# A change to a kernel

A Trainium2 kernel in raw Bass. Each change is traced through the code before it is run; then its result is given, and at the end why.

## The inputs

From the reference program:

~~~python
D_MODEL = 2048
BATCH = 1
SEQ = 512
DEPTH = 1
DEC_BATCH = 8
DEC_SEQ = 1
PAST_LEN = 256
PAGE_SIZE = 128
HEAD_DIM = 128
N_HEADS = D_MODEL // 256
N_KV = N_HEADS // 4
GQA_R = N_HEADS // N_KV
D_NSA = N_HEADS * HEAD_DIM
D_GM = D_MODEL // 2
SGU_GROUPS = D_GM // 128
SGU_GW = D_GM // SGU_GROUPS
CHUNK = 128
CMP_LEN = 32
CMP_STRIDE = 16
SEL_LEN = 64
N_SEL = 16
WINDOW = 512
N_BUCKETS = 32
MAX_DIST = 128
D_FF = 4 * D_MODEL
QBLOCK = 128
EPS = 1e-6
NEG = -1e30
FORCE = 1e6
N_IN = 2 * D_GM + D_NSA + 3 * 2 * N_KV * HEAD_DIM + 3 * N_HEADS + 2 * D_MODEL
kernel_name = 'hybrid_gmlp_nsa_decode_step'
_drawn_inputs = setup_inputs
def setup_inputs(seed: int = 0) -> dict:
    key = jax.random.key(seed)
    ks = jax.random.split(key, 32)
    n_pages = PAST_LEN // PAGE_SIZE
    n_pool = (5 * DEC_BATCH * n_pages) // 4
    win_buf = min(WINDOW, PAST_LEN)
    nrm = lambda k, shape, scale: jax.random.normal(k, shape, jnp.float32) * scale
    gain = lambda k, shape: 1.0 + 0.02 * jax.random.normal(k, shape, jnp.float32)
    page_table = jax.random.permutation(ks[0], n_pool)[:DEC_BATCH * n_pages]
    page_table = page_table.reshape(DEC_BATCH, n_pages).astype(jnp.int32)
    return {
        'x_prompt': nrm(ks[1], (BATCH, SEQ, D_MODEL), 1.0),
        'x_sample': nrm(ks[2], (DEC_BATCH, DEC_SEQ, D_MODEL), 1.0),
        'cache_cmp_kv': nrm(ks[3], (DEPTH, n_pool, PAGE_SIZE, 2, N_KV, HEAD_DIM), 1.0),
        'cache_sel_kv': nrm(ks[4], (DEPTH, n_pool, PAGE_SIZE, 2, N_KV, HEAD_DIM), 1.0),
        'state_win_kv': nrm(ks[5], (DEPTH, DEC_BATCH, win_buf, 2, N_KV, HEAD_DIM), 1.0),
        'page_table': page_table,
        'rel_bias': nrm(ks[6], (N_BUCKETS, N_HEADS), 0.5),
        'g_mix_norm': gain(ks[7], (DEPTH, D_MODEL)),
        'w_in': nrm(ks[8], (DEPTH, D_MODEL, N_IN), D_MODEL ** -0.5),
        'g_sgu': gain(ks[9], (DEPTH, D_GM)),
        'w_sgu': nrm(ks[10], (DEPTH, SGU_GROUPS, CHUNK, CHUNK), 0.5 * CHUNK ** -0.5),
        'b_sgu': 1.0 + nrm(ks[11], (DEPTH, SGU_GROUPS, CHUNK), 0.1),
        'g_q': gain(ks[12], (DEPTH, HEAD_DIM)),
        'g_k': gain(ks[13], (DEPTH, 3, HEAD_DIM)),
        'pos_cmp_k': nrm(ks[14], (DEPTH, CMP_LEN, HEAD_DIM), 0.1),
        'w_cmp_k': nrm(ks[15], (DEPTH, CMP_LEN, HEAD_DIM, HEAD_DIM), (CMP_LEN * HEAD_DIM) ** -0.5),
        'pos_cmp_v': nrm(ks[16], (DEPTH, CMP_LEN, HEAD_DIM), 0.1),
        'w_cmp_v': nrm(ks[17], (DEPTH, CMP_LEN, HEAD_DIM, HEAD_DIM), (CMP_LEN * HEAD_DIM) ** -0.5),
        'w_proj_gmlp': nrm(ks[18], (DEPTH, D_GM, D_MODEL), D_GM ** -0.5),
        'w_proj_nsa': nrm(ks[19], (DEPTH, D_NSA, D_MODEL), D_NSA ** -0.5),
        'w_out': nrm(ks[20], (DEPTH, D_MODEL, D_MODEL), D_MODEL ** -0.5),
        'g_mlp_norm': gain(ks[21], (DEPTH, D_MODEL)),
        'w_up': nrm(ks[22], (DEPTH, D_MODEL, D_FF), D_MODEL ** -0.5),
        'w_down': nrm(ks[23], (DEPTH, D_FF, D_MODEL), D_FF ** -0.5),
    }
def setup_inputs(seed=0):
    import zlib
    import numpy as np
    out = dict(_drawn_inputs(seed))
    spreads = {}
    factors = {'g_mix_norm': 2.73,
     'g_sgu': 2.832,
     'g_q': 8.0,
     'g_k': 8.0,
     'pos_cmp_k': 8.0,
     'g_mlp_norm': 3.158}
    for name, (base, spread) in spreads.items():
        noise = np.random.default_rng([zlib.crc32(name.encode()), seed]).standard_normal(out[name].shape)
        drawn = base * np.exp(spread * noise) if base else spread * noise
        out[name] = jnp.asarray(drawn.astype(out[name].dtype))
    for name, factor in factors.items():
        out[name] = (out[name] * factor).astype(out[name].dtype)
    return out
~~~

## The kernel

This version passes the check below. Parts that the changes do not touch are left out, as marked.

~~~python
from contextlib import ExitStack, contextmanager
import numpy as np
import concourse.bass as bass
from concourse import mybir
F32 = mybir.dt.float32
F32R = mybir.dt.float32r
I32 = mybir.dt.int32
ALU = mybir.AluOpType
ACT = mybir.ActivationFunctionType
P = 128
D_MODEL, SEQ, DEC, PAST, PAGE = 2048, 512, 8, 256, 128
HD, NH, NKV, REP = 128, 8, 2, 4
D_GM, GRP, D_FF = 1024, 8, 8192
# ... lines 14 to 18 left out
TOK = SEQ + DEC
HT = TOK // 2
KT = D_MODEL // P
CH = 4
CK = KT // CH
CW = CK * P
MB = D_MODEL // P
NCH = SEQ // P
NPG = PAST // PAGE
U_CMP, U_KV, U_Q, U_VU, U_GATE = 0, 4, 12, 20, 36
U_PROJ = U_GATE + 2 * MB
U_OUT = U_PROJ + MB
U_FF = U_OUT + MB
FG = D_FF // D_MODEL
# ... lines 33 to 38 left out
W_USED = W_ALL
# ... lines 40 to 44 left out
class Steps:
    def __init__(self, eng, sem):
        self.eng, self.sem, self.n, self.local = eng, sem, 0, 0
    def did(self, ins):
        ins.then_inc(self.sem, 1)
        self.local += 1
        self.n = self.n + 1
        self.eng.wait_ge(self.sem, self.n)
    @contextmanager
    def loop(self, first, last, per):
        with self.eng.Fori(first, last) as i:
            before, start = self.local, self.n
            self.n = start + (i - first) * per
            yield i
            assert self.local - before == per, (self.local - before, per)
        self.local = before + per * (last - first)
        self.n = start + per * (last - first)
def build(nc, t):
    with ExitStack() as ctx:
        def sem(name):
            return ctx.enter_context(nc.semaphore(name))
# ... lines 66 to 69 left out
        def at(name, shape, offset, dt=F32):
            assert offset % 32 == 0, name
            size = 4 * int(np.prod(shape[1:]))
            assert offset + size <= nc.sbuf_usable_end, (name, offset + size - nc.sbuf_usable_end)
            return nc.alloc_sbuf_tensor_at(name, shape, dt, offset=offset)
# ... lines 75 to 82 left out
        a_hi = new("a_hi", [P, KT, TOK], F32R)
        a_lo = new("a_lo", [P, KT, TOK], F32R)
        ones = new("ones", [P, P])
# ... lines 86 to 88 left out
        na = new("na", [P, TOK])
        nr = new("nr", [P, TOK])
        nq = new("nq", [P, TOK])
        rstd = new("rstd", [P, TOK])
# ... lines 93 to 98 left out
        g_qs = gains[:, 44:45]
# ... lines 100 to 116 left out
        q_t = new("q_t", [P, NH, TOK])
# ... lines 118 to 120 left out
        vc_t = new("vc_t", [P, NKV, W_USED])
# ... lines 122 to 126 left out
        x_raw = at("x_raw", [P, KT, TOK], r1)
        u_t = at("u_t", [P, GRP, TOK], r1)
        v_t = at("v_t", [P, GRP, TOK], r1 + 4 * GRP * TOK)
# ... lines 130 to 137 left out
        r2 = top[0]
        w_cmp = new("w_cmp", [P, 2, CJ, HD])
        pages = new("pages", [P, 2, NPG, 512])
        r2_end = top[0]
        stage = at("stage", [P, 4, 512], r2 + 8192)
# ... lines 143 to 148 stand in the diff
        pt_win = at("pt_win", [P, NCH, P], r2 + 10240)
        pt_cmp = at("pt_cmp", [32, P], r2 + 12288)
        r3 = top[0]
        sq = new("sq", [P, TOK])
        acc_v = new("acc_v", [P, TOK])
# ... lines 154 to 159 left out
        toep = new("toep", [P, SEQ])
        q_h = new("q_h", [P, SEQ])
# ... lines 162 to 167 left out
        b_hi = at("b_hi", [P, KT, TOK], zone, F32R)
        b_lo = at("b_lo", [P, KT, TOK], zone + 4 * KT * TOK, F32R)
# ... lines 170 to 175 left out
        aux = nc.alloc_psum_tensor("aux", [P, 4, 512], F32)
        rel_d = dram("rel_d", [NH, NREL])
        toep_d = dram("toep_d", [NH, P, SEQ])
# ... lines 179 to 185 left out
        a_ready = sem("a_ready")
        b_ready = sem("b_ready")
        act_hi = sem("act_hi")
        act_src = sem("act_src")
        x_loaded = [sem(f"x_loaded{n}") for n in range(CH)]
        gains_loaded = sem("gains_loaded")
# ... lines 192 to 197 stand in the diff
        norm_base = sem("norm_base")
        norm_guess = sem("norm_guess")
        z_made = mm_read
        z_read = sem("z_read")
# ... lines 202 to 207 left out
        rel_stored, toep_stored = sem("rel_stored"), sem("toep_stored")
        toep_loaded = sem("toep_loaded")
# ... lines 210 to 215 left out
        kc_made, vc_made = sem("kc_made"), sem("vc_made")
# ... lines 217 to 229 left out
        smp_static = sem("smp_static")
# ... lines 231 to 233 left out
        q_copied, v_copied = sem("q_copied"), sem("v_copied")
        scored, s_max, s_exp, probs = sem("scored"), sem("s_max"), sem("s_exp"), sem("probs")
# ... lines 236 to 243 left out
        dve_step, act_step, pool_step = sem("dve_step"), sem("act_step"), sem("pool_step")
# ... lines 245 to 253 left out
        def straight(n):
            return (n // 2, n % 2)
# ... lines 256 to 261 left out
        def mm_use(u):
            return num(u)
# ... lines 264 to 279 stand in the diff
        CONSTS = 16 * 3
        N_NORM_K, N_NORM_C, N_NORM_V, N_NORM_X2 = 1, 9, 14, 15
        def n_norm_q(h):
            return 5 + h + (1 if h >= NH // 2 else 0)
# ... lines 284 to 302 left out
        def _(pe):
            def unit(u, ah, al, ready, need, hooks=(), before=None, projections=False,
                     first_hook=None):
# ... lines 306 to 308 left out
                for c in range(CH):
# ... lines 310 to 315 left out
                    else:
                        v = u[1]
                        if c == 0 and not (type(n) is int and n < 2):
                            pe.wait_ge(mm_read, before(u) if before else mm_use(u) - 1)
                    first = c % 2 == 0 if projections else c == 0
                    final = c % 2 == 1 if projections else c == CH - 1
                    for k in range(CK):
                        kt = CK * c + k
# ... lines 324 to 332 left out
            def norm_sum(n, src=None, made=None):
                src = sq if src is None else src
                pe.wait_ge(*(made or (squared, n)))
                pe.wait_ge(norm_base, n)
                for h in range(2):
                    last = pe.matmul(aux[:, h, 0:HT], ones[:, :], src[:, h * HT:(h + 1) * HT],
                                     start=True, stop=True)
                last.then_inc(summed, 1)
            def turn_v(j):
                def go():
                    pe.wait_ge(z_made, U_KV + 2 * j + 2)
                    pe.wait_ge(v_row_made, j)
                    pe.wait_ge(page_read, 4 * j + 4)
                    for k in range(NCH):
                        last = pe.transpose(aux[:, 2, k * P:(k + 1) * P], z[:, 1, k * P:(k + 1) * P], ident[:, :])
                    last.then_inc(v_turned, 1)
                return go
            def turn_pages(b):
                def go():
                    p = b % 2
                    pe.wait_ge(page_loaded[p], 16 * NPG * (b // 2 + 1))
                    pe.wait_ge(v_row_made, b // 2)
                    pe.wait_ge(page_read, NPG * b)
                    for g in range(NPG):
                        for q in range(4):
                            last = pe.transpose(aux[:, 2 + g, q * P:(q + 1) * P],
                                                pages[:, p, g, q * P:(q + 1) * P], ident[:, :])
                        last.then_inc(page_turned, 1)
                return go
            x_need = lambda c: CK * (c + 1)
            def rel_row_sums():
                pe.wait_ge(consts_loaded, CONSTS)
# ... lines 365 to 378 stand in the diff
            pe.wait_ge(rel_done, 1)
            for j in range(4):
                unit(straight(U_KV + 2 * j), a_hi, a_lo, a_ready, x_need,
# ... lines 382 to 384 left out
            def compress(n):
                def go():
                    kv, part = divmod(n, CMP_LEN // CJ)
                    if n == 0:
                        pe.wait_ge(page_read, NPG * DEC)
# ... lines 390 to 402 left out
            def gate_sums():
                pe.wait_ge(wg_split, 1)
                pe.wait_ge(page_read, NPG * DEC)
# ... lines 406 to 420 left out
            def key_windows_sum():
                pe.wait_ge(squared, N_NORM_C)
                pe.wait_ge(norm_base, N_NORM_C)
                pe.matmul(aux[:, 0, 0:NKV * W_USED], ones[:, :], sq[:, 0:NKV * W_USED], start=True, stop=True
                          ).then_inc(summed, 1)
            def turn_windows():
# ... lines 427 to 436 left out
            def smp_values(b):
                def go():
# ... lines 439 to 448 left out
            def smp_turn_keys(b):
                def go():
# ... lines 451 to 460 left out
            def smp_scores(b):
                def go():
# ... lines 463 to 477 left out
            def smp_turn_probs(b):
                def go():
# ... lines 480 to 489 left out
            def smp_attend(b):
                def go():
                    pe.wait_ge(smp_pmade, b + 1)
                    pe.wait_ge(values_loaded, 48 * b + 48)
                    for g in range(NKV):
# ... lines 495 to 499 left out
                        for br in range(2):
                            pe.matmul(o, v_new_r[0:1, 2 * br + g, :], cut(4 + br, 1), start=False, stop=False)
# ... lines 502 to 515 stand in the diff
            def scores(g, h, i):
                def go():
                    a = NCH * h + i
                    pe.wait_ge(q_copied, h + 1)
# ... lines 520 to 524 left out
                    pe.matmul(aux[:, 2, 0:seen(i)], qi, kc_t[:, g, 0:seen(i)], start=True, stop=True
                              ).then_inc(scored, 1)
                return go
            def turn_probs(g, h, i):
                def go():
                    pe.wait_ge(probs, NCH * h + i + 1)
                    for n, src in enumerate((p_s, p_w)):
                        for k in range(i + 1):
                            pe.transpose(aux[:, n, k * P:(k + 1) * P], src[:, k * P:(k + 1) * P], ident[:, :])
                    pe.transpose(aux[0:seen(i), 2, 0:P], p_c[:, 0:seen(i)], ident[:, :]).then_inc(p_turned, 1)
                return go
            def attend(g, h, i):
                def go():
                    pe.wait_ge(pt_sel_made, NCH * h + i + 1)
                    pe.wait_ge(pt_made, NCH * h + i + 1)
# ... lines 540 to 548 left out
            def turn_group(h):
                def go():
                    pe.wait_ge(v_copied, h + 1)
                    pe.wait_ge(b7_read, 6 * h + 2)
                    for k in range(NCH):
                        last = pe.transpose(aux[:, 3, k * P:(k + 1) * P], v_g[:, k * P:(k + 1) * P], ident[:, :])
                    last.then_inc(b7_made, 1)
                return go
            def mix_group(h):
                def go():
                    pe.wait_ge(w_masked, 1)
                    pe.wait_ge(b7_read, 6 * h + 4)
                    for k in range(NCH):
                        last = pe.matmul(aux[:, 3, k * P:(k + 1) * P], vr_g[:, k, :], wm[:, h, :],
                                         start=True, stop=True)
                    last.then_inc(b7_made, 1)
# ... lines 565 to 572 left out
            with pe.Fori(0, MB // 2) as i:
                for p in range(2):
                    unit((U_PROJ // 2 + i, p), a_hi, a_lo, a_ready, lambda c: KT + CK * (c + 1),
                         projections=True)
            late = lambda u: num(u) + MB - 1
# ... lines 578 to 593 stand in the diff
            run = act.activation
            def hi(u, c):
                n = num(u)
# ... lines 597 to 600 left out
                run(w_hi[:, c, :], raw(u, c), ACT.Copy).then_inc(hi_split, 1)
            def beside(u, jobs=(), first=None):
                if first:
                    first()
                for c in range(CH):
                    hi(after(u), c)
                    if c < len(jobs) and jobs[c]:
                        jobs[c]()
            def guess(n, w=TOK):
                act.wait_ge(norm_base, n + 1)
                steps.did(run(nr[:, 0:w], na[:, 0:w], ACT.Ln))
                steps.did(run(nr[:, 0:w], nr[:, 0:w], ACT.Exp, scale=-0.5))
                run(nq[:, 0:w], nr[:, 0:w], ACT.Square).then_inc(norm_guess, 1)
            act.dma_start(gains[:, 0:44], t["gains"]).then_inc(gains_loaded, 16)
            act.wait_ge(gains_loaded, 16)
            for c in range(CH):
                hi(straight(0), c)
# ... lines 618 to 626 stand in the diff
            def square(n, u, src):
                act.wait_ge(z_made, num(u) + 1)
                act.wait_ge(summed, n)
                run(sq[:, :], src, ACT.Square).then_inc(squared, 1)
# ... lines 631 to 645 left out
            def wg_hi():
                act.wait_ge(wg_loaded, 16)
                run(wg_parts[:, :, 0:N_GATE], wg_raw[:, :, :], ACT.Copy).then_inc(wg_hi_made, 1)
            def gates_tanh():
                act.wait_ge(gz_made, 1)
                run(gz[:, :, :], gz[:, :, :], ACT.Tanh, scale=0.5).then_inc(gz_tanh, 1)
            def square_windows():
                act.wait_ge(kc_made, 1)
                act.wait_ge(summed, N_NORM_C)
                run(sq[:, 0:NKV * W_USED], kc_t[:, :, :].rearrange("p g w -> p (g w)"), ACT.Square
                    ).then_inc(squared, 1)
            for h in range(NH):
                n = U_Q + h
                jobs = [None, (lambda: guess(n_norm_q(h - 1))) if h else (lambda: (wg_hi(), v_rows(3))), None, None]
# ... lines 660 to 665 left out
            def smp_exps(b):
                act.wait_ge(smp_max, b + 1)
                for n, w in enumerate((PAST + 1, PAST + 1, W_SAMPLE)):
                    last = run(sp[:, n, 0:w], sp[:, n, 0:w], ACT.Exp, bias=mn[0:NH, n:n + 1],
                               accum_out=ls[0:NH, GATE_OF[n]:GATE_OF[n] + 1])
                last.then_inc(smp_exp, 1)
            def smp_ks_in(b):
                act.wait_ge(smp_kturned, 2 * b + 1)
                run(ks_t[:, :, 0:PAST], aux[:, 0, :].rearrange("p (g k) -> p g k", g=NKV), ACT.Copy,
                    scale=g_k[:, 1:2]).then_inc(smp_ks, 1)
# ... lines 676 to 691 stand in the diff
                    last = run(x[:, 0:w], x[:, 0:w], ACT.Exp, bias=mn[:, n:n + 1],
                               accum_out=ls[:, GATE_OF[n]:GATE_OF[n] + 1])
                last.then_inc(s_exp, 1)
            def probs_out(a, i):
# ... lines 696 to 707 stand in the diff
                run(v_g[:, :], v_t[:, h, :], ACT.Copy).then_inc(v_copied, 1)
            def mixed(kt):
                act.wait_ge(chunk_done, CH * (U_PROJ - 1) + kt // CK + 1)
                src = u_t[:, kt, :] if kt < GRP else q_t[:, kt - GRP, :]
                run(a_hi[:, kt, :], src, ACT.Copy).then_inc(act_hi, 1)
# ... lines 713 to 723 stand in the diff
                        jobs[:2] = [lambda: load_bias(h + 1), lambda: copy_queries(h + 1)]
                    if i == NCH - 1 and not ahead:
                        jobs = [lambda: mixed_chunk(0), None, jobs[2], None]
# ... lines 727 to 738 stand in the diff
                mixed_chunk(c)
            def split_hi(count, dst, src, func=ACT.Copy):
                act.wait_ge(act_src, count)
                run(dst, src, func).then_inc(act_hi, 1)
            with steps.loop(0, MB // 2, 0) as i:
                for p in range(2):
                    beside((U_PROJ // 2 + i, p))
                    split_hi(1 + 2 * i + p, b_hi[:, 2 * i + p, :], cm[:, :])
            with steps.loop(0, MB // 2, 0) as i:
# ... lines 748 to 756 stand in the diff
                if more(u):
                    beside(u)
            ff_loops(act, up, down)
# ... lines 760 to 762 left out
        def _(dve):
# ... lines 764 to 769 left out
            def beside(u, jobs=(), first=None):
                if first:
                    first()
                for c in range(CH):
                    lo(after(u), c)
                    if c < len(jobs) and jobs[c]:
                        jobs[c]()
            def mean(n, count, w=None):
                dve.wait_ge(summed, n + 1)
                dst, src = (halves(na[:, :]), aux[:, 0:2, 0:HT]) if w is None else (na[:, 0:w], aux[:, 0, 0:w])
                dve.tensor_scalar(dst, src, 1.0 / count, EPS, ALU.mult, ALU.add).then_inc(norm_base, 1)
            def newton(n, dst, w=TOK):
                dve.wait_ge(norm_guess, n + 1)
                steps.did(dve.scalar_tensor_tensor(nq[:, 0:w], nq[:, 0:w], -0.5, na[:, 0:w], ALU.mult, ALU.mult))
                steps.did(dve.scalar_tensor_tensor(dst, nq[:, 0:w], 1.5, nr[:, 0:w], ALU.add, ALU.mult))
            def scale_out(u, dst):
                dve.wait_ge(chunk_done, CH * num(u) + CH)
                dve.tensor_tensor(halves(dst), pair(u[1]), halves(rstd[:, :]), ALU.mult).then_inc(mm_read, 1)
# ... lines 788 to 794 left out
            steps.did(dve.tensor_scalar(g_qs, g_q, HD ** -0.5, None, ALU.mult))
            for c in range(CH):
                lo(straight(0), c)
                for kt in range(CK * c, CK * (c + 1)):
# ... lines 799 to 804 stand in the diff
                if 2 <= n < U_KV + 2:
                    dve.wait_ge(z_copied, n - 1)
                if n > U_KV + 1 and n % 2 == 1:
                    dve.wait_ge(v_row_made, min((n - U_KV) // 2, 4))
            for n in range(U_KV):
# ... lines 810 to 814 left out
                scale_out(straight(n), z[:, n % 2, :])
            def key_norm(j):
                newton(N_NORM_K + j, nr[:, :])
                dve.scalar_tensor_tensor(k_t[:, j, :], z[:, 0, :], g_k[:, 1 + j // 2:2 + j // 2], nr[:, :],
# ... lines 819 to 825 stand in the diff
                    dve.tensor_copy(kv_t[:, :, bass.ds(SEQ + PAST * h + PAGE * k, PAGE)],
                                    aux[:, 2 + k, :].rearrange("p (q n) -> p q n", q=4)).then_inc(page_read, 1)
# ... lines 828 to 842 left out
            def compressed(kv, dst, made):
                dve.wait_ge(cmp_used, (kv + 1) * CMP_LEN // CJ)
                src = aux[:, 2 + kv, 0:NKV * (W_ALL + 1)].rearrange("p (g w) -> p g w", g=NKV)
                steps.did(dve.tensor_copy(vs_tmp[:, kv:kv + 1], src[:, 0, W_ALL:W_ALL + 1]))
                dve.tensor_scalar(dst[:, :, :], src[:, :, 0:W_USED], vs_tmp[:, kv:kv + 1], None, ALU.add
                                  ).then_inc(made, 1)
            def gates_in():
                dve.wait_ge(gates_summed, 1)
                dve.tensor_tensor(halves(g_t[:, :]), aux[0:2 * N_GATE, 2:4, 0:HT],
                                  halves(rstd[0:2 * N_GATE, :]), ALU.mult).then_inc(g_t_made, 1)
# ... lines 853 to 858 left out
            def gates_out():
                dve.wait_ge(gz_tanh, 1)
                dve.tensor_scalar(gates[:, :, :], gz[:, :, :], 0.5, 0.5, ALU.mult, ALU.add).then_inc(gates_made, 1)
# ... lines 862 to 866 left out
            def windows_turned():
                dve.wait_ge(vcp_turned, 1)
                dve.tensor_copy(vc_p[0:W_PROMPT, :, :],
                                aux[0:W_PROMPT, 2, 0:NKV * P].rearrange("p (g d) -> p g d", g=NKV)
                                ).then_inc(vcp_made, 1)
            for h in range(NH):
                n = U_Q + h
                jobs = [None, None, None, None]
# ... lines 875 to 891 left out
            def smp_copies(b):
                dve.tensor_copy(v_new_b, v_new[:, :, bass.ds(b, 1)].rearrange("p s o -> p (s o)"))
                dve.tensor_copy(vc_b[:, :, 0:W_SAMPLE],
                                vc_t[:, :, bass.ds(SEQ // STRIDE + b * (PAST // STRIDE), W_SAMPLE)]
# ... lines 896 to 907 stand in the diff
            def smp_scale_keys(b):
                dve.wait_ge(smp_guess, b + 1)
                steps.did(dve.tensor_tensor(k_q, k_r, k_r, ALU.mult))
                steps.did(dve.scalar_tensor_tensor(k_q, k_q, -0.5, k_a, ALU.mult, ALU.mult))
# ... lines 912 to 917 left out
            def smp_values_in(b):
                dve.wait_ge(smp_vturned, b + 1)
                dve.tensor_copy(v_new_r[:, :, :], aux[0:1, 2, :].rearrange("p (s d) -> p s d", s=4))
                dve.tensor_copy(vc_s[0:W_SAMPLE, :, :],
                                aux[0:W_SAMPLE, 3, 0:NKV * P].rearrange("p (g d) -> p g d", g=NKV)
                                ).then_inc(smp_vmade, 1)
            def smp_keys_in(b):
# ... lines 925 to 934 left out
            def smp_softmax(b):
# ... lines 936 to 945 left out
                dve.tensor_scalar(mn[0:NH, :], mx[0:NH, :], -1.0, None, ALU.mult).then_inc(smp_max, 1)
            def smp_divide(b):
# ... lines 948 to 955 left out
            def smp_probs_out(b):
                dve.wait_ge(smp_pturned, b + 1)
                dve.tensor_copy(pt_s[:, 0:4 * NH], aux[:, 0, 0:4 * NH])
                dve.tensor_copy(pt_s[0:1, 4 * NH:6 * NH], aux[0:1, 0, 4 * NH:6 * NH])
                dve.tensor_copy(pt_s[0:W_SAMPLE, 6 * NH:7 * NH], aux[0:W_SAMPLE, 0, 6 * NH:7 * NH]
                                ).then_inc(smp_pmade, 1)
            def smp_result(b):
                dve.wait_ge(smp_out, b + 1)
                carry(nc.vector)
# ... lines 965 to 989 stand in the diff
                    dve.scalar_tensor_tensor(v_t[:, g, :], v_t[:, g, :], g_sgu[:, g:g + 1], nr[:, :],
                                             ALU.mult, ALU.mult)
            def v_norm():
                newton(N_NORM_V, nr[:, :])
                dve.wait_ge(z_read, 2 * GRP)
                v_scaled(0, 1)
            def v_norm_end():
                v_scaled(GRP - 2, GRP - 1)
                dve.scalar_tensor_tensor(v_t[:, GRP - 1, :], v_t[:, GRP - 1, :], g_sgu[:, GRP - 1:GRP], nr[:, :],
                                         ALU.mult, ALU.mult).then_inc(v_normed, 1)
# ... lines 1000 to 1008 left out
            def softmax(h, a, i):
                dve.wait_ge(scored, a + 1)
                if i == 0:
                    dve.wait_ge(toep_loaded, 16 * h + 16)
# ... lines 1013 to 1022 left out
                dve.tensor_scalar(mn, mx, -1.0, -0.1 * NEG, ALU.mult, ALU.min).then_inc(s_max, 1)
# ... lines 1024 to 1031 left out
            def group(h, i):
# ... lines 1033 to 1044 left out
            def probs_out(a, i):
                dve.wait_ge(p_turned, a + 1)
                dve.tensor_copy(pt_win[:, 0:i + 1, :], aux[:, 1, 0:P * (i + 1)].rearrange("p (k q) -> p k q", k=i + 1))
                dve.tensor_copy(pt_cmp[0:seen(i), :], aux[0:seen(i), 2, 0:P]).then_inc(pt_made, 1)
            def mixed_chunk(c):
                for kt in range(CK * c, CK * (c + 1)):
                    src = u_t[:, kt, :] if kt < GRP else q_t[:, kt - GRP, :]
                    dve.wait_ge(act_hi, KT + kt + 1)
                    dve.tensor_tensor(a_lo[:, kt, :], src, a_hi[:, kt, :].bitcast(F32), ALU.subtract
                                      ).then_inc(a_ready, 1)
            def head(h, extra=()):
                for i in range(NCH):
# ... lines 1057 to 1059 left out
                    jobs = [[lambda: divide(h, a, i)], [lambda: group(h, i)] if i >= 2 else [],
# ... lines 1061 to 1065 left out
                    beside(u, [together(fs) for fs in jobs], first=lambda: softmax(h, a, i))
                    dve.wait_ge(g_stored[i % 2], 32 * h + 16 * (i // 2))
                    scale_out(u, z[:, i % 2, :])
# ... lines 1069 to 1076 stand in the diff
            with steps.loop(REP, NH - 1, 16) as h:
                head(h)
            head(NH - 1, [[None] * CH] * 3 + [[lambda: mixed_chunk(0), None, None, None]])
# ... lines 1080 to 1082 left out
            with steps.loop(0, MB // 2, 0) as i:
                for p in range(2):
# ... lines 1085 to 1087 left out
                    def first():
# ... lines 1089 to 1092 left out
                    dve.wait_ge(chunk_done, CH * n + CH)
                    dve.tensor_tensor(halves(cb[:, :]), pair(1), halves(g_in[:, p, 1, :]), ALU.mult).then_inc(mm_read, 1)
                    dve.wait_ge(mm_read, 2 * n - U_PROJ + 2)
                    dve.tensor_tensor(cm[:, :], ca[:, :], cb[:, :], ALU.add).then_inc(act_src, 1)
                    dve.wait_ge(act_src, m + 1)
                    dve.wait_ge(act_hi, 2 * KT + m + 1)
                    dve.tensor_tensor(b_lo[:, m, :], cm[:, :], b_hi[:, m, :].bitcast(F32), ALU.subtract
                                      ).then_inc(b_ready, 1)
            with steps.loop(0, MB // 2, 0) as i:
                for p in range(2):
# ... lines 1103 to 1106 left out
                    dve.wait_ge(chunk_done, CH * num(u) + CH)
                    dve.tensor_tensor(halves(x2[:, m, :]), pair(p), halves(z[:, p, :]), ALU.add).then_inc(mm_read, 1)
                    dve.wait_ge(mm_read, num(u) + MB + 1)
                    dve.tensor_scalar(na[:, :], x2[:, m, :], g_mlp[:, bass.ds(m, 1)], None, ALU.mult
                                      ).then_inc(act_src, 1)
                    dve.wait_ge(act_src, 1 + MB + m)
# ... lines 1113 to 1125 stand in the diff
                dve.wait_ge(mm_read, num(u) + MB + 1)
                dve.tensor_tensor(na[:, :], z[:, p, :], z[:, p, :], ALU.mult).then_inc(act_src, 1)
                dve.wait_ge(act_src, 1 + 2 * MB + MB * f + m)
                dve.wait_ge(act_hi, 4 * KT + MB * f + m + 1)
                dve.tensor_tensor(b_lo[:, m, :], na[:, :], b_hi[:, m, :].bitcast(F32), ALU.subtract
                                  ).then_inc(b_ready, 1)
            def down(f, i, p):
                m = 2 * i + p
                u = (U_FF // 2 + MB // 2 + MB * f + i, p)
                if more(u):
                    beside(u)
                dve.wait_ge(chunk_done, CH * num(u) + CH)
                dve.tensor_tensor(halves(x2[:, m, :]), pair(p), halves(x2[:, m, :]), ALU.add).then_inc(mm_read, 1)
            ff_loops(dve, up, down)
        @block.gpsimd
        def _(pool):
# ... lines 1142 to 1146 left out
            steps.did(pool.memset(rb[NB:NB + 1, :], NEG))
            steps.did(pool.memset(ident[:, :], 0.0))
            steps.did(pool.affine_select(out=ident[:, :], in_=ident[:, :], compare_op=ALU.not_equal, fill=1.0,
                                         base=0, pattern=[[-1, P]], channel_multiplier=1))
# ... lines 1151 to 1160 stand in the diff
                pool.dma_start(w_cmp[:, n % 2, :, :], t["w_cmp"][n]).then_inc(cmp_loaded[n % 2], 16)
            def load_pages(h, p):
                for k in range(NPG):
# ... lines 1164 to 1168 left out
            pool.wait_ge(a_ready, KT)
            pool.wait_ge(summed, 1)
            for s in range(4):
                pool.dma_start(kv_t[:, s, L_ALL:KVT_W], t["pos"][s // NKV]).then_inc(pos_loaded, 16)
            for n in range(U_KV):
                pool.wait_ge(z_made, n + 1)
                pool.tensor_copy(kv_t[:, n, 0:SEQ], z[:, n % 2, 0:SEQ]).then_inc(z_copied, 1)
# ... lines 1176 to 1180 left out
            pool.dma_start(toep_d, bass.AP(tensor=rel_d.tensor, offset=P - 1,
                                           ap=[[NREL, NH], [-1, P], [1, SEQ]])).then_inc(toep_stored, 16)
# ... lines 1183 to 1188 left out
            pool.wait_ge(page_turned, NPG * DEC)
# ... lines 1190 to 1210 left out
            def smp_pair(b, ahead):
# ... lines 1212 to 1264 left out
def _layout(a):
# ... lines 1266 to 1279 left out
    pairs = lambda f, s: np.stack([f, s], 1).reshape(-1, P, KT * P)
    up, down = a["w_up"][0], a["w_down"][0]
# ... lines 1282 to 1335 left out
~~~

## The check

Each version is built for the chip and then run in the instruction-level simulator with its race detector on. The run must end, and the outputs must be finite and agree with the reference within bounds. A version can fail by a data race, a semaphore race, a deadlock, NaN or inf, wrong values, a read of memory that it has not written, or a refusal by the build. The simulator fills memory that was never written with NaN and refuses most reads of bytes that still belong to an earlier tile.

## Change 1, to the kernel above

~~~diff
--- before.py
+++ after.py
@@ -143,6 +143,7 @@
         v_new_r = at("v_new_r", [1, 4, HD], r2)
         vc_s = at("vc_s", [16, NKV, HD], r2 + 2048)
         pt_s = at("pt_s", [P, 64], r2 + 3072)
+        junk = at("junk", [P, 8, HD], r2 + 4096)
         wm = at("wm", [P, GRP, P], r2)
         b_bc = at("b_bc", [P, GRP, P], r2 + 4096)
         pt_sel = at("pt_sel", [P, NCH, P], r2 + 8192)
@@ -192,6 +193,8 @@
         consts_loaded = sem("consts_loaded")
         consts_set = sem("consts_set")
         x_squared = sem("x_squared")
+        x_odd_squared = sem("x_odd_squared")
+        x_summed = sem("x_summed")
         x_added = sem("x_added")
         squared = sem("squared")
         summed = sem("summed")
@@ -264,16 +267,19 @@
         def more(u):
             return not (type(u[0]) is int and num(u) == UNITS - 1)
         def ff_loops(eng, up, down):
-            def group(f, pairs):
-                with eng.Fori(0, MB // 2) as i:
+            def group(f, first, pairs):
+                with eng.Fori(first, MB // 2) as i:
                     for p in range(2):
                         up(f, i, p)
                 with eng.Fori(0, pairs) as i:
                     for p in range(2):
                         down(f, i, p)
-            with eng.Fori(0, FG - 1) as f:
-                group(f, MB // 2)
-            group(FG - 1, MB // 2 - 1)
+            for p in range(2):
+                up(0, 0, p)
+            group(0, 1, MB // 2)
+            with eng.Fori(1, FG - 1) as f:
+                group(f, 0, MB // 2)
+            group(FG - 1, 0, MB // 2 - 1)
             for p in range(2):
                 down(FG - 1, MB // 2 - 1, p)
         GATE_OF = (1, 2, 0)
@@ -365,14 +371,23 @@
                 pe.matmul(aux[0:NH, 2, 0:512], rb[:, :], oh[:, 0:512], start=True, stop=True)
                 pe.matmul(aux[0:NH, 3, 0:NREL - 512], rb[:, :], oh[:, 512:NREL], start=True, stop=True
                           ).then_inc(rel_made, 1)
-            def x_sum():
-                pe.wait_ge(consts_set, 1)
-                pe.wait_ge(x_added, KT)
-                for h in range(2):
-                    last = pe.matmul(aux[:, h, 0:HT], ones[:, :], acc_v[:, h * HT:(h + 1) * HT],
-                                     start=True, stop=True)
-                last.then_inc(summed, 1)
-            unit(straight(0), a_hi, a_lo, a_ready, x_need, [None, None, None, x_sum])
+            def x_sum(c):
+                def go():
+                    pe.wait_ge(consts_set, 1)
+                    pe.wait_ge(x_odd_squared, CK // 2 * (c + 1))
+                    for n in range(CK // 2):
+                        for h in range(2):
+                            last = pe.matmul(aux[:, h, 0:HT], ones[:, :], (z[:, 1, :], sq[:, :])[n][:, h * HT:(h + 1) * HT],
+                                             start=c == 0 and n == 0, stop=False)
+                    last.then_inc(x_summed, 1)
+                    if c == CH - 1:
+                        pe.wait_ge(x_added, KT // 2)
+                        for h in range(2):
+                            last = pe.matmul(aux[:, h, 0:HT], ones[:, :], acc_v[:, h * HT:(h + 1) * HT],
+                                             start=False, stop=True)
+                        last.then_inc(summed, 1)
+                return go
+            unit(straight(0), a_hi, a_lo, a_ready, x_need, [x_sum(c) for c in range(CH)])
             unit(straight(1), a_hi, a_lo, a_ready, x_need, [None, rel_row_sums])
             for n in range(2, U_KV):
                 unit(straight(n), a_hi, a_lo, a_ready, x_need)
@@ -502,14 +517,14 @@
                         last = pe.matmul(o, vc_s[0:W_SAMPLE, g, :], cut(6, W_SAMPLE), start=False, stop=True)
                     last.then_inc(smp_out, 1)
                 return go
-            unit((U_VU // 2, 0), a_hi, a_lo, a_ready, x_need,
-                 [lambda: norm_sum(n_norm_q(NH - 1)), turn_windows, smp_values(0), smp_turn_keys(0)])
-            unit((U_VU // 2, 1), a_hi, a_lo, a_ready, x_need,
-                 [None, None, smp_turn_probs(0), smp_attend(0)], first_hook=smp_scores(0))
+            def smp_pair(b, hooks):
+                unit((U_VU // 2 + b, 0), a_hi, a_lo, a_ready, x_need, hooks)
+                unit((U_VU // 2 + b, 1), a_hi, a_lo, a_ready, x_need,
+                     [smp_scores(b), None, smp_turn_probs(b), smp_attend(b)])
+            smp_pair(0, [lambda: norm_sum(n_norm_q(NH - 1)), turn_windows,
+                         lambda: (smp_values(0)(), smp_turn_keys(0)())])
             with pe.Fori(1, DEC) as b:
-                unit((U_VU // 2 + b, 0), a_hi, a_lo, a_ready, x_need,
-                     [smp_values(b), smp_turn_keys(b), smp_scores(b)])
-                unit((U_VU // 2 + b, 1), a_hi, a_lo, a_ready, x_need, [smp_turn_probs(b), smp_attend(b)])
+                smp_pair(b, [smp_values(b), None, smp_turn_keys(b)])
             pe.wait_ge(smp_read, DEC)
             norm_sum(N_NORM_V, acc_v, (v_acc, GRP))
             pe.wait_ge(norm_base, N_NORM_V + 1)
@@ -578,16 +593,22 @@
             with pe.Fori(0, MB // 2) as i:
                 for p in range(2):
                     unit((U_OUT // 2 + i, p), b_hi, b_lo, b_ready, x_need, before=late)
+            def up(f, i, p):
+                unit((U_FF // 2 + MB * f + i, p), a_hi, a_lo, a_ready, lambda c: 2 * KT + CK * (c + 1), before=late)
+            def down(f, i, p):
+                unit((U_FF // 2 + MB // 2 + MB * f + i, p), b_hi, b_lo, b_ready,
+                     lambda c: KT + KT * f + CK * (c + 1), before=late)
+            up(0, 0, 0)
             norm_sum(N_NORM_X2, acc_x, (x2_squared, MB))
-            with pe.Fori(0, FG) as f:
-                with pe.Fori(0, MB // 2) as i:
-                    for p in range(2):
-                        unit((U_FF // 2 + MB * f + i, p), a_hi, a_lo, a_ready,
-                             lambda c: 2 * KT + CK * (c + 1), before=late)
-                with pe.Fori(0, MB // 2) as i:
-                    for p in range(2):
-                        unit((U_FF // 2 + MB // 2 + MB * f + i, p), b_hi, b_lo, b_ready,
-                             lambda c: KT + KT * f + CK * (c + 1), before=late)
+            up(0, 0, 1)
+            for first, groups in ((1, (0, 1)), (0, (1, FG))):
+                with pe.Fori(*groups) as f:
+                    with pe.Fori(first, MB // 2) as i:
+                        for p in range(2):
+                            up(f, i, p)
+                    with pe.Fori(0, MB // 2) as i:
+                        for p in range(2):
+                            down(f, i, p)
         @block.scalar
         def _(act):
             steps = Steps(act, act_step)
@@ -618,9 +639,9 @@
                 act.wait_ge(x_loaded[c], 16)
                 for kt in range(CK * c, CK * (c + 1)):
                     run(a_hi[:, kt, :], x_raw[:, kt, :], ACT.Copy, scale=g_mix[:, kt:kt + 1]).then_inc(act_hi, 1)
-                    if kt >= 2:
-                        act.wait_ge(x_added, kt - 1)
-                    run(z[:, kt % 2, :], x_raw[:, kt, :], ACT.Square).then_inc(x_squared, 1)
+                    if kt % 2 == 0:
+                        act.wait_ge(x_added, kt // 2)
+                        run(z[:, 0, :], x_raw[:, kt, :], ACT.Square).then_inc(x_squared, 1)
             def store(n):
                 act.wait_ge(z_made, n + 1)
                 act.dma_start(t["kv_t"][n], z[:, n % 2, :]).then_inc(z_stored[n % 2], 16)
@@ -676,16 +697,25 @@
             def gelu(b, p, dst):
                 act.wait_ge(z_made, U_VU + 2 * b + p + 1)
                 run(dst[:, b, :], z[:, p, :], ACT.Gelu_apprx_tanh).then_inc(z_read, 1)
-            beside((U_VU // 2, 0), [lambda: guess(n_norm_q(NH - 1)), None, None, lambda: smp_ks_in(0)])
-            gelu(0, 0, v_t)
-            beside((U_VU // 2, 1), [lambda: smp_exps(0)])
-            gelu(0, 1, u_t)
-            with steps.loop(1, DEC, 0) as b:
-                beside((U_VU // 2 + b, 0), [None, lambda: smp_ks_in(b), None, lambda: smp_exps(b)])
+            def load_bias(h):
+                act.wait_ge(s_max, NCH * h)
+                act.dma_start(toep[:, :], toep_d[h]).then_inc(toep_loaded, 16)
+            def copy_queries(h):
+                act.wait_ge(scored, NCH * h)
+                run(q_h[:, :], q_t[:, h, 0:SEQ], ACT.Copy).then_inc(q_copied, 1)
+            def smp_pair(b):
                 gelu(b, 0, v_t)
-                beside((U_VU // 2 + b, 1))
+                beside((U_VU // 2 + b, 1), [lambda: smp_exps(b)])
                 gelu(b, 1, u_t)
-            guess(N_NORM_V)
+            beside((U_VU // 2, 0), [lambda: guess(n_norm_q(NH - 1)), None, lambda: smp_ks_in(0)])
+            smp_pair(0)
+            with steps.loop(1, DEC - 1, 0) as b:
+                beside((U_VU // 2 + b, 0), [None, None, lambda: smp_ks_in(b)])
+                smp_pair(b)
+            act.wait_ge(toep_stored, 16)
+            load_bias(0)
+            beside((U_VU // 2 + DEC - 1, 0), [None, lambda: copy_queries(0), lambda: smp_ks_in(DEC - 1)])
+            smp_pair(DEC - 1)
             def exps(a, i):
                 act.wait_ge(s_max, a + 1)
                 for n, (x, w) in enumerate(((p_s, P * (i + 1)), (p_w, P * (i + 1)), (p_c, seen(i)))):
@@ -696,12 +726,6 @@
                 act.wait_ge(p_turned, a + 1)
                 run(pt_sel[:, 0:i + 1, :], aux[:, 0, 0:P * (i + 1)].rearrange("p (k q) -> p k q", k=i + 1),
                     ACT.Copy).then_inc(pt_sel_made, 1)
-            def load_bias(h):
-                act.wait_ge(s_max, NCH * h)
-                act.dma_start(toep[:, :], toep_d[h]).then_inc(toep_loaded, 16)
-            def copy_queries(h):
-                act.wait_ge(scored, NCH * h)
-                run(q_h[:, :], q_t[:, h, 0:SEQ], ACT.Copy).then_inc(q_copied, 1)
             def copy_values(h):
                 act.wait_ge(v_normed, 1)
                 act.wait_ge(b7_read, 6 * h)
@@ -713,11 +737,11 @@
             def mixed_chunk(c):
                 for kt in range(CK * c, CK * (c + 1)):
                     mixed(kt)
-            def head(h, ahead):
+            def head(h, ahead, extra=None):
                 for i in range(NCH):
                     a = NCH * h + i
                     u = (U_GATE // 2 + 2 * h + i // 2, i % 2)
-                    jobs = [None, None, lambda: probs_out(a, i), None]
+                    jobs = [extra if i == 0 else None, None, lambda: probs_out(a, i), None]
                     if i == 2:
                         jobs[0] = lambda: copy_values(h)
                     if i == NCH - 1 and ahead:
@@ -727,12 +751,11 @@
                     beside(u, jobs, first=lambda: exps(a, i))
                     act.wait_ge(z_made, num(u) + 1)
                     run(z[:, i % 2, :], z[:, i % 2, :], ACT.Tanh, scale=0.5).then_inc(g_tanh, 1)
-            act.wait_ge(toep_stored, 16)
-            load_bias(0)
-            copy_queries(0)
-            for g in range(NKV):
-                with steps.loop(REP * g, REP * (g + 1) - g, 0) as h:
-                    head(h, True)
+            head(0, True, lambda: guess(N_NORM_V))
+            with steps.loop(1, REP, 0) as h:
+                head(h, True)
+            with steps.loop(REP, NH - 1, 0) as h:
+                head(h, True)
             head(NH - 1, False)
             act.wait_ge(b7_read, 6 * NH)
             for c in range(1, CH):
@@ -748,9 +771,10 @@
                 for p in range(2):
                     beside((U_OUT // 2 + i, p))
                     split_hi(1 + MB + 2 * i + p, a_hi[:, 2 * i + p, :], na[:, :])
-            guess(N_NORM_X2)
             def up(f, i, p):
                 beside((U_FF // 2 + MB * f + i, p))
+                if type(f) is int and f == 0 and type(i) is int:
+                    guess(N_NORM_X2) if p == 0 else None
                 split_hi(1 + 2 * MB + MB * f + 2 * i + p, b_hi[:, 2 * i + p, :], z[:, p, :], ACT.Square)
             def down(f, i, p):
                 u = (U_FF // 2 + MB // 2 + MB * f + i, p)
@@ -799,6 +823,10 @@
                     dve.wait_ge(act_hi, kt + 1)
                     dve.scalar_tensor_tensor(a_lo[:, kt, :], x_raw[:, kt, :], g_mix[:, kt:kt + 1],
                                              a_hi[:, kt, :].bitcast(F32), ALU.mult, ALU.subtract).then_inc(a_ready, 1)
+                dve.wait_ge(x_summed, c)
+                for n, kt in enumerate(range(CK * c + 1, CK * (c + 1), 2)):
+                    dve.tensor_tensor((z[:, 1, :], sq[:, :])[n], x_raw[:, kt, :], x_raw[:, kt, :], ALU.mult
+                                      ).then_inc(x_odd_squared, 1)
             def z_free(n):
                 if 2 <= n < U_Q + 2:
                     dve.wait_ge(z_stored[n % 2], 16 * min(n // 2, U_Q // 2))
@@ -819,7 +847,7 @@
                                          ALU.mult, ALU.mult)
             def query_norm(h, p):
                 newton(n_norm_q(h), nr[:, :])
-                dve.scalar_tensor_tensor(q_t[:, h, :], z[:, p, :], g_qs, nr[:, :], ALU.mult, ALU.mult)
+                steps.did(dve.scalar_tensor_tensor(q_t[:, h, :], z[:, p, :], g_qs, nr[:, :], ALU.mult, ALU.mult))
             def pages_in(h):
                 for k in range(NPG):
                     dve.wait_ge(page_turned, 2 * h + k + 1)
@@ -896,12 +924,10 @@
                                 ).then_inc(smp_static, 1)
             def smp_norms(b):
                 dve.wait_ge(keys_loaded, 48 * b + 48)
-                dve.wait_ge(smp_static, b + 1)
                 for n in range(4):
                     for g in range(NKV):
                         k = stage[:, n, g * HD:(g + 1) * HD]
-                        junk = (na, nr)[n // 2][:, (2 * (n % 2) + g) * HD:(2 * (n % 2) + g + 1) * HD]
-                        last = dve.tensor_tensor_reduce(junk, k, k, 1.0, 0.0, ALU.mult, ALU.add,
+                        last = dve.tensor_tensor_reduce(junk[:, 2 * n + g, :], k, k, 1.0, 0.0, ALU.mult, ALU.add,
                                                         k_ss[:, 2 * n + g:2 * n + g + 1])
                 steps.did(last)
                 dve.tensor_scalar(k_a, k_ss, 1.0 / HD, EPS, ALU.mult, ALU.add).then_inc(smp_base, 1)
@@ -965,25 +991,24 @@
                 dve.tensor_copy(q_t[:, :, bass.ds(SEQ + b, 1)].rearrange("p h o -> p (h o)"), aux[:, 1, 0:NH]
                                 ).then_inc(smp_read, 1)
             dve.wait_ge(consts_set, 2)
-            beside((U_VU // 2, 0), [lambda: (compressed(1, vc_t, vc_made), mean(n_norm_q(NH - 1), HD)),
-                                    lambda: (query_norm(NH - 1, 1), smp_copies(0), smp_norms(0)),
-                                    lambda: (windows_turned(), smp_scale_keys(0), smp_values_in(0)),
-                                    lambda: smp_keys_in(0)])
-            scale_out((U_VU // 2, 0), z[:, 0, :])
+            def smp_pair(b):
+                scale_out((U_VU // 2 + b, 0), z[:, 0, :])
+                beside((U_VU // 2 + b, 1), [lambda: smp_softmax(b), lambda: smp_divide(b), lambda: smp_probs_out(b)])
+                dve.wait_ge(z_read, 2 * b)
+                scale_out((U_VU // 2 + b, 1), z[:, 1, :])
+                smp_result(b)
+            beside((U_VU // 2, 0), [lambda: (smp_scale_keys(0), mean(n_norm_q(NH - 1), HD)),
+                                    lambda: (windows_turned(), query_norm(NH - 1, 1)),
+                                    lambda: (smp_values_in(0), smp_keys_in(0))],
+                   first=lambda: (compressed(1, vc_t, vc_made), smp_copies(0), smp_norms(0)))
             dve.wait_ge(gate_loaded, 16)
-            beside((U_VU // 2, 1), [lambda: smp_softmax(0), lambda: smp_divide(0), lambda: smp_probs_out(0)])
-            scale_out((U_VU // 2, 1), z[:, 1, :])
-            smp_result(0)
+            smp_pair(0)
             with steps.loop(1, DEC, 7) as b:
-                beside((U_VU // 2 + b, 0), [lambda: smp_scale_keys(b), lambda: (smp_values_in(b), smp_keys_in(b)),
-                                            lambda: smp_softmax(b)],
+                beside((U_VU // 2 + b, 0), [lambda: smp_scale_keys(b), lambda: smp_values_in(b),
+                                            lambda: smp_keys_in(b)],
                        first=lambda: (smp_copies(b), smp_norms(b)))
                 dve.wait_ge(z_read, 2 * b - 1)
-                scale_out((U_VU // 2 + b, 0), z[:, 0, :])
-                beside((U_VU // 2 + b, 1), [lambda: smp_probs_out(b), lambda: smp_result(b)],
-                       first=lambda: smp_divide(b))
-                dve.wait_ge(z_read, 2 * b)
-                scale_out((U_VU // 2 + b, 1), z[:, 1, :])
+                smp_pair(b)
             mean(N_NORM_V, D_GM)
             def v_scaled(first, last):
                 for g in range(first, last):
@@ -1069,8 +1094,8 @@
                     dve.wait_ge(b7_made, 6 * h + (1, 2, 4, 6)[i])
                     dve.tensor_copy(q_t[:, h, P * i:P * (i + 1)], aux[:, 3, 0:P]).then_inc(b7_read, 1)
             dve.wait_ge(gates_made, 1)
-            head(0, [[None, v_norm, lambda: v_scaled(1, 2), lambda: v_scaled(2, 3)],
-                     [lambda: v_scaled(3, 4), lambda: v_scaled(4, 6), None, v_norm_end],
+            head(0, [[None, None, v_norm, lambda: v_scaled(1, 2)],
+                     [lambda: v_scaled(2, 3), lambda: v_scaled(3, 5), lambda: v_scaled(5, 6), v_norm_end],
                      [None, None, None, smp_gating]])
             with steps.loop(1, REP, 16) as h:
                 head(h)
@@ -1113,13 +1138,14 @@
                     dve.wait_ge(act_hi, 3 * KT + m + 1)
                     dve.tensor_tensor(a_lo[:, m, :], na[:, :], a_hi[:, m, :].bitcast(F32), ALU.subtract
                                       ).then_inc(a_ready, 1)
-            dve.wait_ge(a_ready, 3 * KT)
-            mean(N_NORM_X2, D_MODEL)
-            newton(N_NORM_X2, rstd[:, :])
             def up(f, i, p):
                 m = 2 * i + p
                 u = (U_FF // 2 + MB * f + i, p)
                 beside(u)
+                if type(f) is int and f == 0 and type(i) is int and p == 0:
+                    dve.wait_ge(a_ready, 3 * KT)
+                    mean(N_NORM_X2, D_MODEL)
+                    newton(N_NORM_X2, rstd[:, :])
                 dve.wait_ge(chunk_done, CH * num(u) + CH)
                 dve.scalar_tensor_tensor(halves(z[:, p, :]), pair(p), 0.0, halves(rstd[:, :]), ALU.max, ALU.mult
                                          ).then_inc(mm_read, 1)
@@ -1151,10 +1177,10 @@
             pool.memset(ones[:, :], 1.0).then_inc(consts_set, 1)
             pool.wait_ge(consts_set, 1)
             steps.did(pool.memset(acc_v[:, :], 0.0))
-            for kt in range(KT):
-                pool.wait_ge(x_squared, kt + 1)
-                pool.wait_ge(x_added, kt)
-                pool.tensor_tensor(acc_v[:, :], acc_v[:, :], z[:, kt % 2, :], ALU.add).then_inc(x_added, 1)
+            for n in range(KT // 2):
+                pool.wait_ge(x_squared, n + 1)
+                pool.wait_ge(x_added, n)
+                pool.tensor_tensor(acc_v[:, :], acc_v[:, :], z[:, 0, :], ALU.add).then_inc(x_added, 1)
             steps.did(pool.memset(minus_half, -0.5))
             pool.memset(qm[:, :, :], 0.0).then_inc(consts_set, 1)
             def load_w_cmp(n):
~~~

### Trace

1. Hunks in order.
- New SBUF tensor `junk` [P, 8, 128] at r2+4096, 4096 bytes per partition.
- New semaphores `x_odd_squared`, `x_summed`.
- `ff_loops` peels up(0,0,p); f=0 runs with first=1.
- `x_sum` becomes a hook per chunk c, accumulating `z[:,1,:]` and `sq` into aux banks 0,1, then `acc_v`.
- PE sample hooks regrouped by `smp_pair`: values, key turn, then scores, probs, attend.
- PE FF: up(0,0,0), `norm_sum(N_NORM_X2)`, up(0,0,1), loops.
- ACT squares only even kt, into `z[:,0,:]`.
- ACT sample phase peeled; `load_bias(0)` and `copy_queries(0)` move into pair DEC-1; `guess(N_NORM_V)` moves into head 0; `guess(N_NORM_X2)` moves into up.
- DVE squares odd kt into `z[:,1,:]` and `sq`.
- `query_norm` gains a step wait.
- `smp_norms` drops `smp_static >= b+1` and writes `junk`.
- DVE sample order changed; `v_norm` one slot later; X2 mean and newton move into up.
- Pool adds KT/2 = 8 squares from `z[:,0,:]`.

2. The x sum, KT=16, CK=4. DVE chunk c writes kt=4c+1 to `z[:,1]` and 4c+3 to `sq`; `x_odd_squared` reaches 2(c+1), which PE waits for. DVE waits `x_summed >= c` before overwriting; `x_summed` rides on the last matmul of hook c-1, and the Trainium skill's PSUM page states matmuls complete in program order. `x_raw[:,kt]` for DVE is covered by `act_hi >= kt+1`, which follows `x_loaded[c]`. `start` is set only at c=0, n=0, once per bank h, so no group clears another. ACT waits `x_added >= kt//2`: kt=0 waits 0, kt=2 waits 1, kt=14 waits 7; pool trip n waits `x_squared >= n+1`; PE waits `x_added >= 8`. Later writes of `z` by `scale_out` follow `mean(0)`, which needs `summed >= 1`; ACT's `square` waits `summed >= n`. All 16 tiles are summed once.

3. Deadlock in that phase? Hook c needs DVE's squares of chunk c, which need `x_summed >= c` from hook c-1, earlier on PE. DVE issues `a_ready` for chunk c before that wait. ACT's wait is met by pool, which needs only ACT. No cycle.

4. `junk` covers r2+4096..8191. `pt_s` ends at 3072+256 = 3328, `stage` starts at 8192. It overlaps `b_bc` and the upper part of `w_cmp`. `smp_norms(0)` follows `compressed(1, ...)`, which waits `cmp_used` at its full count, and waits `keys_loaded`, a load into the same reused zone. The load of `b_bc` is in lines left out. Writes of `junk` for b and b+1 are separated by `steps.did(last)`. Nothing reads `junk`. No fault shown.

5. Dropped `smp_static` wait: it guarded `na`/`nr` as scratch; `junk` no longer aliases them. The reduce reads `stage` only. That closes.

6. DVE pair 0 order is now `compressed(1, vc_t, vc_made)`, then `smp_copies(0)`, then `smp_norms(0)`. `compressed` ends with `tensor_scalar(dst...)` writing `vc_t` and `.then_inc(made, 1)`, with no wait by DVE. `smp_copies` issues a copy of `v_new`, then `tensor_copy(vc_b..., vc_t[:, :, ds(...)])`, a read of `vc_t`. The printed body of `smp_copies` holds no wait, and no `wait_ge(vc_made)` stands between. Is the read ordered after the write? In the passing order, `query_norm(NH-1)` lay between them: `newton` waits `norm_guess` and runs two `steps.did` waits, each waiting for completion of a later DVE instruction, which ordered the `vc_t` write. Now only one unsynchronised instruction intervenes. The Trainium skill's VectorE page states that a same-engine read-after-write needs a semaphore; it also notes that one intervening op removed the staleness in measurement, but that is a timing observation, not an ordering by semaphore. So write and read of `vc_t` have no wait between them, on every schedule. This is a data race in SBUF.

7. Same move, a second question: `smp_copies(0)` now precedes `query_norm(NH-1, 1)`. Lines 891 to 895 of `smp_copies` are all printed, ending in `.then_inc(smp_static, 1)`; it reads `v_new` and `vc_t`, not `q_t`. The new `steps.did` on `query_norm` orders the head-7 write of `q_t` before `smp_keys_in(0)`, whose body is left out. `query_norm` reads `z[:,1]` before `scale_out` rewrites it. If `query_norm` runs inside a `steps.loop` its count would change; the head loop printed is a Python `range`, so no assert fires.

8. Sample pair 0 for deadlock. DVE: `smp_norms(0)` increments `smp_base`; job 0 `smp_scale_keys(0)` waits `smp_guess >= 1`, whose producer is left out (pool holds a `smp_pair`). Then `mean` waits `summed` from PE hook 0; ACT `guess` follows; `windows_turned` needs PE hook 1; `smp_values_in`, `smp_keys_in` need PE hook 2. ACT `smp_ks_in(0)` in job 2 needs `smp_kturned >= 1` from the same hook. No cycle among printed lines. PE `smp_turn_keys(0)` writes aux bank 0 after `mean` read banks 0,1; its waits are left out.

9. Loop count: per trip `smp_norms` 1 step, `smp_scale_keys` and the rest unchanged; the same functions run once per b, so 7 holds. `z_read >= 2b-1` precedes scale_out to `z[:,0]`, `z_read >= 2b` precedes that to `z[:,1]`: b=1 gives 1 and 2, b=7 gives 13 and 14, matching gelu order.

10. `copy_queries(0)` reads `q_t[:,0,0:512]`; `smp_result` writes column 512+b, disjoint. `toep` and `q_h` lie after r3, apart from the sample buffers. `guess(N_NORM_V)` in head 0 job 0 waits `norm_base >= 15`, from `mean(N_NORM_V)` before DVE's head 0; `exps(0,0)` before it needs `softmax`, which precedes `v_norm`. `v_scaled` covers 0,1,2,3-4,5, and `v_norm_end` 6,7. Complete.

11. FF peel. PE runs up(0,0,0), then `norm_sum`, whose results DVE takes after `beside(u)`; the hi/lo splits for unit up(0,0,1) are issued before those waits, and the last weights of unit up(0,0,0) came from the previous `beside`. `mean` overwrites `na` after `a_ready >= 48`. `rstd` is set by `newton` before its first use. ACT: `guess` precedes `split_hi`. Unit order on PE, ACT and DVE agrees: f=0 i=0, i=1..7, down 0..7, f=1..3.

12. Weighing. The sums, counts and deadlock questions close. Step 6 finds a read of `vc_t` two instructions after its write on DVE, with the ordering waits of the passing version moved after it. It occurs on every schedule in sample pair 0, and nothing earlier fails in the printed lines. The forecast is a data race.

Verdict before the run: it fails with a data race (chance of passing: 14 in 100).

### Result

The version failed with a data race.

~~~text
RaceCondition: Single-core race (core 0)
READ(vc_t_67) without proper synchronization with prior op WRITE(vc_t_67) which is DVE instruction #212, but this READ is only synchronized with DVE instructions through #211.
Prior Instruction I-8406 : DVE TensorScalarPtr wait:S[dve_step]>=39 out=[dt.float32@vc_t_67_set:[[320, 128], [1, 320]]] in=[dt.float32@aux_set+1536:[[2048, 128], [161, 2], [1, 160]], dt.float32@small_62_set+137:[[192, 128], [1, 1]]] op0=AluOpType.add reverse0=False op1=AluOpType.bypass reverse1=False apply_transpose=False is_tensor_scalar_addr=False is_scalar_tensor_tensor=False is_tensor_tensor_scan=False negate_second_output=False  update:S[vc_made]++1
Current Instruction I-8408 : DVE TensorCopy out=[dt.float32@vc_b_105_set:[[32, 128], [16, 2], [1, 15]]] in=[dt.float32@vc_t_67_set+32:[[320, 128], [160, 2], [1, 15]]]  update:S[smp_static]++1
~~~

## Trying a fix

Step 6 names this fault. Write I-8406, DVE #212, carries `dve_step` >= 39 and raises `vc_made`; read I-8408 raises `smp_static` and is ordered only through #211. Waiting for `vc_made` >= 1 before `smp_copies(0)` supplies the order and keeps the new sequence.

~~~diff
--- before.py
+++ after.py
@@ -1001,5 +1001,5 @@
                                     lambda: (windows_turned(), query_norm(NH - 1, 1)),
                                     lambda: (smp_values_in(0), smp_keys_in(0))],
-                   first=lambda: (compressed(1, vc_t, vc_made), smp_copies(0), smp_norms(0)))
+                   first=lambda: (compressed(1, vc_t, vc_made), dve.wait_ge(vc_made, 1), smp_copies(0), smp_norms(0)))
             dve.wait_ge(gate_loaded, 16)
             smp_pair(0)
~~~

`compressed(1, vc_t, vc_made)` raises `vc_made` when its write of `vc_t` completes, and the only wait added stands after it on DVE, so the read is ordered and the wait cannot deadlock. No step count or space changes. The remaining risk is a fault later in the run that this one hid: `junk` against the left-out loads of its zone, or `guess(N_NORM_V)` in head 0 against left-out users of `na` and `nr`. Chance of passing: 72 in 100.

The patched version passed the check.

The run confirms that the missing order of `vc_t` was the fault that stopped this version, and that no later fault shows in the check; the patched version was not run on a chip. The wait cures the fault. It also stands before the copy of `v_new`, which does not need it; just before the copy into `vc_b` it would order the same pair. The other hunks were run only together.

## Why change 1 failed

The rule behind the message: a read on DVE needs a wait or an explicit drain covering the earlier write, even when DVE itself made that write. Before the change, the `steps.did` waits of `newton` inside `query_norm(NH - 1, 1)`, on later DVE instructions, covered the write.

Harm on a chip is unclear (not run). The Trainium skill's "VectorE: DVE Perf Modes" says a same-engine read-after-write can read stale data, but also that one intervening DVE op removed this in measurement. One such op stands here; the message reports the missing wait, not stale data.

The trace in hindsight. Step 6 decided it, with the right pair.

Step 7's "Lines 891 to 895 of `smp_copies`" is false: 891 is left out, and the function spans 892 to 896. Its reading of the body holds.

Resting on left-out lines: step 2 (`mean(0)` before `scale_out`), step 4 (the `b_bc` load; "upper part" needs `CJ`), step 7 (`smp_keys_in`), step 8 (`smp_guess`, the waits of `smp_turn_keys`), step 9 (the count 7), step 10 (placement of `toep`, `q_h`). The patched version adds only the one wait and passes, so these doubts close for the check, as do the forecast's about `junk` and `guess(N_NORM_V)`.

To carry over. When jobs are reordered on one engine in raw Bass, list for each moved access the wait that covered the earlier access to the same bytes, including incidental step waits inside the jobs that moved away. A `then_inc` on the writer orders nothing on DVE by itself: DVE must wait on it, on a later DVE compute instruction, or on an increment that another engine issues after it has itself waited for one of these, or run an explicit drain.
